# A change to a kernel

A Trainium2 kernel in Tile. Each change is traced through the code before it is run; then its result is given, and at the end why.

## The inputs

From the reference program:

~~~python
D_MODEL = 1024
BATCH = 1
SEQ = 512
DEPTH = 2
GDN_HEADS = 4
GDN_HEAD_DIM = 128
CONV_WIDTH = 4
GDN_CHUNK = 64
DIFF_HEADS = 4
DIFF_QK_DIM = 64
DIFF_V_DIM = 2 * DIFF_QK_DIM
FOX_HEADS = 8
FOX_HEAD_DIM = D_MODEL // FOX_HEADS
D_FF = 4 * D_MODEL
PLE_DIM = 256
ROPE_THETA = 10000.0
Q_BLOCK = 128
EPS = 1e-6
NEG_INF = -1e30
N_EVEN = (DEPTH + 1) // 2
N_ODD = DEPTH // 2
GDN_QK = GDN_HEADS * GDN_HEAD_DIM
GDN_V = GDN_HEADS * GDN_HEAD_DIM
DIFF_Q = DIFF_HEADS * 2 * DIFF_QK_DIM
DIFF_V = DIFF_HEADS * DIFF_V_DIM
EVEN_SPLITS = [3 * GDN_QK, GDN_V, GDN_HEADS, GDN_HEADS, DIFF_Q, DIFF_Q, DIFF_V]
EVEN_IN = sum(EVEN_SPLITS)
EVEN_MIX = GDN_V + DIFF_V
ODD_MIX = FOX_HEADS * FOX_HEAD_DIM
ODD_SPLITS = [ODD_MIX, ODD_MIX, ODD_MIX, ODD_MIX, FOX_HEADS]
ODD_IN = sum(ODD_SPLITS)
kernel_name = 'hybrid_gdn_diffattn_fox_trunk'
_first_inputs = setup_inputs
~~~

The reference program's inputs, by name, type and shape:

~~~text
x: float32 [1, 512, 1024]
p: float32 [2, 1, 512, 256]
positions: int32 [1, 512]
norm_mix: float32 [2, 1024]
norm_mlp: float32 [2, 1024]
norm_final: float32 [1024]
w_in_even: float32 [1, 1024, 3592]
conv_w: float32 [1, 4, 1536]
a_log: float32 [1, 4]
dt_bias: float32 [1, 4]
gdn_norm: float32 [1, 128]
lam_q1: float32 [1, 64]
lam_k1: float32 [1, 64]
lam_q2: float32 [1, 64]
lam_k2: float32 [1, 64]
diff_norm: float32 [1, 128]
w_out_even: float32 [1, 1024, 1024]
w_in_odd: float32 [1, 1024, 4104]
b_forget: float32 [1, 8]
w_out_odd: float32 [1, 1024, 1024]
w_mlp_up: float32 [2, 1024, 4096]
w_mlp_down: float32 [2, 4096, 1024]
w_ple_proj: float32 [2, 256, 1024]
w_ple_gate: float32 [2, 1024, 1024]
~~~

## The kernel

This version passes the check below. Parts that the changes do not touch are left out, as marked.

~~~python
import math
from contextlib import ExitStack
import numpy as np
import concourse.bass as bass
import concourse.tile as tile
from concourse import mybir
from concourse._compat import with_exitstack
F32 = mybir.dt.float32
F32R = mybir.dt.float32r
I32 = mybir.dt.int32
AF = mybir.ActivationFunctionType
ALU = mybir.AluOpType
AX = mybir.AxisListType
PSUM = bass.MemoryType.PSUM
P = 128
T = 512
NT = T // P
D = 1024
KT = D // P
FF = 4096
HA = 4
HB = 4
HC = 8
# ... lines 24 to 28 left out
LAMBDA_INIT = 0.8 - 0.6 * math.exp(-0.3 * 0)
C_Q, C_K, C_V, C_Z, C_BA, C_QB, C_KB, C_VB = 0, 512, 1024, 1536, 2048, 2056, 2568, 3080
# ... lines 31 to 34 left out
TWO_PI = 2.0 * math.pi
def constants():
# ... lines 37 to 39 left out
    blocks = {"ident": row == col, "le": row <= col, "gt": row > col}
# ... lines 41 to 43 left out
    parts = [np.where(v, f(1), f(0)) for v in blocks.values()]
    parts.append(np.where(col <= row, f(0), f(NEG)))
    names = list(blocks) + ["cmask"]
    inv = (np.float64(10000.0) ** (-np.arange(0, 64, 2, dtype=np.float64) / 64)).astype(f)
# ... lines 48 to 52 left out
    parts.append(cols)
    return names, np.ascontiguousarray(np.concatenate(parts, axis=1), dtype=f)
CONST_NAMES, CONST = constants()
# ... lines 56 to 67 stand in the diff
    cp = ctx.enter_context(tc.tile_pool(name="cp", bufs=1))
# ... lines 69 to 75 stand in the diff
        return pmm.tile([P, T], F32, tag="mm", name="mm")
    def aux():
        return pax.tile([P, T], F32, tag="ax", name="ax", bufs=2)
    def aux2():
        return pax.tile([P, T], F32, tag="ax2", name="ax2", bufs=6 - MM)
    def hl():
        t = hlp.tile([P, 2, T], F32R, tag="hl", name="hl")
        return t[:, 0, :], t[:, 1, :]
# ... lines 84 to 89 left out
    def copy_hi(hi, src):
        S.activation(out=hi, in_=src, func=AF.Copy)
    def sub_lo(lo, src, hi):
        V.tensor_tensor(out=lo, in0=src, in1=hi.bitcast(F32), op=ALU.subtract)
    def split(hi, lo, src):
        copy_hi(hi, src)
        sub_lo(lo, src, hi)
# ... lines 97 to 100 left out
    S.activation(out=small(1, "warm"), in_=nhalf[:, 0:1], func=AF.Square)
    gen = cp.tile([P, N_GEN * P], F32, name="gen")
    nc.scalar.dma_start(gen, cst[:, 0:N_GEN * P])
    ident, m_le, m_gt = (gen[:, j * P:(j + 1) * P] for j in range(3))
# ... lines 105 to 108 left out
    rstd_b = cp.tile([P, T], F32, name="rstd_b")
    rstd_c = cp.tile([P, NT], F32, name="rstd_c")
    def wload(src, spans, rows=D, r0=0):
        halves = []
        for half in range(rows // (4 * P)):
            raw = rawp.tile([P, 4, 256], F32, tag="raw", name="raw")
            a = r0 + half * 4 * P
            at = 0
            for c0, n in spans:
                nc.sync.dma_start(
                    raw[:, :, at:at + n], src[a:a + 4 * P, c0:c0 + n].rearrange("(k p) c -> p k c", p=P))
                at += n
            w = whp.tile([P, 2, 4, 256], F32R, tag="whl", name="whl")
            split(w[:, 0], w[:, 1], raw)
            halves.append(w)
        return halves
    def gemm_steps(ps, wh, m, act, korder=range(KT), final=True):
        korder = list(korder)
        for j, kt in enumerate(korder):
            w = wh[kt // 4]
            h = w[:, 0, kt % 4, m * P:(m + 1) * P]
            l = w[:, 1, kt % 4, m * P:(m + 1) * P]
            ah, al = act[kt]
            first, last = j == 0, final and j == len(korder) - 1
# ... lines 133 to 157 stand in the diff
            PE.transpose(ps[:, 16 * i:16 * i + 16], yt[:, i * P:(i + 1) * P], ident[0:16, 0:16])
        pv = ps[:, 0:64].rearrange("p (i c) -> p i c", c=16)
        y = pool.tile([P, NT, 8], F32, name="narrow")
        V.tensor_copy(out=y, in_=pv[:, :, 8:16])
        V.tensor_tensor(out=y, in0=pv[:, :, 0:8], in1=y, op=ALU.add)
        return y
    def rsqrt(dst, ss, w, scale, eps=EPS, big=None, V=V):
        t = small(w, "rs_t")
        V.tensor_scalar(out=t, in0=ss, scalar1=scale, scalar2=eps, op0=ALU.mult, op1=ALU.add)
        if big is None:
            G.tensor_tensor(out=dst, in0=t, in1=nhalf[:, 0:w], op=ALU.pow)
            return
        ok = small(w, "rs_ok")
        V.tensor_scalar(out=ok, in0=t, scalar1=big, scalar2=None, op0=ALU.is_lt)
        V.tensor_scalar(out=t, in0=t, scalar1=big, scalar2=None, op0=ALU.min)
        G.tensor_tensor(out=t, in0=t, in1=nhalf[:, 0:w], op=ALU.pow)
        V.tensor_tensor(out=dst, in0=t, in1=ok, op=ALU.mult)
    def norm_tile(k, nrm, wcol):
        hi, lo = hl()
        w = cols[:, wcol + k:wcol + k + 1]
        S.activation(out=hi, in_=xT[k], func=AF.Copy, scale=w)
        V.scalar_tensor_tensor(out=lo, in0=xT[k], scalar=w, in1=hi.bitcast(F32), op0=ALU.mult, op1=ALU.subtract)
        nrm["act"].append((hi, lo))
        if k == 0:
            S.activation(out=nrm["s"], in_=xT[k], func=AF.Square)
        else:
            q = nrm["pool"].tile([P, T], F32, tag="sq", name="sq", bufs=2)
            S.activation(out=q, in_=xT[k], func=AF.Square)
            G.tensor_tensor(out=nrm["s"], in0=nrm["s"], in1=q, op=ALU.add)
    def norm_begin(pool):
        s = pool.tile([P, T], F32, tag="nrm_s", name="nrm_s", bufs=1)
        return {"s": s, "act": [], "pool": pool}
    def norm_end(nrm):
        ps = aux()
# ... lines 192 to 194 left out
        diag = nrm["pool"].tile([P, T], F32, tag="sq", name="diag", bufs=2)
        V.tensor_tensor(out=v3(diag), in0=mid(ident), in1=rstd_c.broadcast_to([P, NT, P]), op=ALU.mult)
        pb = aux()
        PE.matmul(pb, lhsT=ones, rhs=diag, start=True, stop=True)
        S.activation(out=rstd_b, in_=pb, func=AF.Copy)
        return nrm["act"]
    def add_x(m, ps):
        V.tensor_tensor(out=xT[m], in0=ps, in1=xT[m], op=ALU.add)
    def even_mixer(act, first, wba):
        w_in = I["w_in_even"][0]
        with ExitStack() as es:
            gp = es.enter_context(tc.tile_pool(name="gp", bufs=1))
            def sp(name):
                return gp.tile([P, T], F32, tag="sp", name=name, bufs=10)
            def st_(name):
                return gp.tile([P, T], F32, tag="st", name=name, bufs=4)
            def dtmp(name):
                return gp.tile([P, T], F32, tag="d", name=name, bufs=3)
            def dpt(name):
                return gp.tile([P, T], F32, tag="dp", name=name, bufs=4)
            dp = es.enter_context(tc.tile_pool(name="dp", bufs=1, space=bass.MemoryType.DRAM))
            gmask = gp.tile([P, (N_MASK - 4) * P], F32, name="gmask")
            nc.scalar.dma_start(gmask, cst[:, 3 * P:(N_MASK - 1) * P])
            gm = {n: gmask[:, j * P:(j + 1) * P] for j, n in enumerate(CONST_NAMES[3:-1])}
            wbs = gp.tile([P, KT, 16], F32R, name="wbs")
            split(wbs[:, :, 0:8], wbs[:, :, 8:16], wba)
            par = gp.tile([P, 2, HA], F32, name="par")
            nc.scalar.dma_start(par[:, 0, :], I["a_log"][0:1, :].broadcast_to([P, HA]))
# ... lines 223 to 229 stand in the diff
                V.tensor_tensor(out=y, in0=ba[:, :, HA:], in1=par[:, 1, :].unsqueeze(1).broadcast_to([P, NT, HA]),
                                op=ALU.add)
                g = gp.tile([P, NT, HA], F32, name="g")
                log1pexp(g, y, [P, NT, HA], gp)
                V.scalar_tensor_tensor(out=g, in0=y, scalar=0.0, in1=g, op0=ALU.max, op1=ALU.add)
                ea = gp.tile([P, HA], F32, name="ea")
                S.activation(out=ea, in_=par[:, 0, :], func=AF.Exp)
                V.scalar_tensor_tensor(out=g, in0=g, scalar=-1.0, in1=ea.unsqueeze(1).broadcast_to([P, NT, HA]),
                                       op0=ALU.mult, op1=ALU.mult)
                pc = aux()
                gf = g.rearrange("p i h -> p (i h)")
                PE.matmul(pc[:, 0:16], lhsT=m_le, rhs=gf, start=True, stop=True)
                PE.matmul(pc[:, 16:32], lhsT=ones, rhs=gf, start=True, stop=True)
                cum = gp.tile([P, 2, NT, HA], F32, name="cum")
                V.tensor_copy(out=cum.rearrange("p a i h -> p (a i h)"), in_=pc[:, 0:32])
                eg = gp.tile([P, 3, NT, HA], F32, name="eg")
                V.tensor_tensor(out=eg[:, 2], in0=cum[:, 1], in1=cum[:, 0], op=ALU.subtract)
                S.activation(out=eg[:, 0:2], in_=cum, func=AF.Exp)
                S.activation(out=eg[:, 2], in_=eg[:, 2], func=AF.Exp)
                be = gp.tile([P, NT, HA], F32, name="be")
                V.tensor_tensor(out=be, in0=beta, in1=eg[:, 0], op=ALU.mult)
                dump("g", g)
                dump("beta", beta)
                st.update(beta=beta, g=g, egc=eg[:, 0], egl=eg[:, 1], ekd=eg[:, 2], be=be)
            def conv_tile(ps, j, name):
                y = gp.tile([P, T], F32, tag="qkv", name=name, bufs=12)
                w = [cols[:, R_CONV + 12 * a + j:R_CONV + 12 * a + j + 1] for a in range(4)]
                S.activation(out=y, in_=ps, func=AF.Copy, scale=w[3])
                for a in (2, 1, 0):
                    d = 3 - a
                    V.scalar_tensor_tensor(out=y[:, d:], in0=ps[:, :T - d], scalar=w[a], in1=y[:, d:],
                                           op0=ALU.mult, op1=ALU.add)
                S.activation(out=y, in_=y, func=AF.Silu)
                return y
            def hcol(name, h):
                return st[name][:, :, h]
            def bc(ap):
# ... lines 267 to 274 stand in the diff
                    PE.matmul(pd[:, blk[i]], lhsT=b[:, blk[i]], rhs=m_gt, start=True, stop=True)
                S.activation(out=e, in_=pd, func=AF.Exp)
                pdt = aux()
                PE.matmul(pdt, lhsT=m_gt, rhs=b, start=True, stop=True)
                S.activation(out=et, in_=pdt, func=AF.Exp)
# ... lines 280 to 286 stand in the diff
                sq = st_("sq")
                ss = small(NT, "ssk")
                for i in range(NT):
                    S.activation(out=sq[:, blk[i]], in_=pk[:, blk[i]], func=AF.Square, accum_out=ss[:, i:i + 1])
                rk = small(NT, "rk")
# ... lines 292 to 303 stand in the diff
                V.tensor_tensor(out=e, in0=pg, in1=e, op=ALU.mult)
                dg = st_("dg")
                V.tensor_tensor(out=v3(dg), in0=v3(e), in1=mid(gm["base"]), op=ALU.mult)
                lc = gp.tile([P, NT, BASE], F32, tag="lc", name="lc", bufs=2)
                V.tensor_reduce(out=lc, in_=dg.rearrange("p (i b c) -> p i c b", i=NT, c=BASE), axis=AX.X, op=ALU.add)
                lsc = dp.tile([P // BASE, BASE * NT * BASE], F32, tag="lsc", name="lsc", bufs=2)
                nc.scalar.dma_start(lsc.rearrange("b (r n) -> b r n", r=BASE), lc.rearrange("p i c -> p (i c)"))
                lb = gp.tile([P, BASE, NT, BASE], F32, tag="lb", name="lb", bufs=2)
# ... lines 312 to 318 stand in the diff
                u = sp("u")
                S.activation(out=u, in_=pu, func=AF.Copy)
                pv = aux()
                for i in range(NT):
                    PE.transpose(pv[:, blk[i]], vT[:, blk[i]], ident)
                vb = vT
                V.tensor_tensor(out=v3(vb), in0=v3(pv), in1=bc(hcol("beta", h)), op=ALU.mult)
                pq = aux()
                for i in range(NT):
                    PE.matmul(pq[:, blk[i]], lhsT=kT[:, blk[i]], rhs=qT[:, blk[i]], start=True, stop=True)
                V.tensor_tensor(out=et, in0=pq, in1=et, op=ALU.mult)
                kw, kd = kT, kn
                G.tensor_tensor(out=v3(kw), in0=v3(kn), in1=bc(hcol("be", h)), op=ALU.mult)
# ... lines 332 to 344 stand in the diff
                for c in range(BASE - 1, 0, -1):
# ... lines 346 to 363 stand in the diff
                    py = aux()
                    for i in range(NT):
# ... lines 366 to 372 stand in the diff
                    if lv != LEVELS[-1]:
                        pw = aux()
                        for i in range(NT):
# ... lines 376 to 390 stand in the diff
                    if n:
# ... lines 392 to 398 stand in the diff
                        new = gp.tile([P, P], F32, tag="state", name="state", bufs=4)
                        if n:
                            V.scalar_tensor_tensor(out=new, in0=state, scalar=st["egl"][:, n, h:h + 1], in1=ps[:, 0:P],
# ... lines 402 to 406 left out
                    if n:
                        pr = aux()
                        PE.matmul(pr[:, 0:P], lhsT=qT[:, blk[n]], rhs=state, start=True, stop=True)
                        S.activation(out=o[:, blk[n]], in_=pr[:, 0:P], func=AF.Copy,
                                     scale=st["egc"][:, n, h:h + 1])
                        V.tensor_tensor(out=o[:, blk[n]], in0=po[:, 0:P], in1=o[:, blk[n]], op=ALU.add)
                    else:
# ... lines 414 to 420 stand in the diff
                ss = small(NT, "sso")
                for i in range(NT):
                    S.activation(out=sq[:, blk[i]], in_=o[:, blk[i]], func=AF.Square, accum_out=ss[:, i:i + 1])
# ... lines 424 to 468 stand in the diff
                for m in range(2):
                    ps = acc()
                    yield from gemm_steps(ps, w, m, act)
                    rot = dtmp("rot")
                    for b in range(4):
                        S.activation(out=rot[32 * b:32 * b + 32], in_=ps[32 * (b ^ 1):32 * (b ^ 1) + 32], func=AF.Copy)
                    a = dtmp("a")
# ... lines 476 to 487 stand in the diff
                    ps = acc()
# ... lines 489 to 552 stand in the diff
        V.tensor_tensor(out=a, in0=a, in1=y, op=ALU.min)
        S.activation(out=a, in_=a, func=AF.Exp)
        u = pool.tile(shape, F32, name="l1_u")
        V.tensor_scalar(out=u, in0=a, scalar1=1.0, scalar2=None, op0=ALU.add)
        S.activation(out=dst, in_=u, func=AF.Ln)
        d = pool.tile(shape, F32, name="l1_d")
        V.tensor_scalar(out=d, in0=u, scalar1=-1.0, scalar2=None, op0=ALU.add)
        V.tensor_tensor(out=a, in0=a, in1=d, op=ALU.subtract)
        V.reciprocal(out=u, in_=u)
        V.tensor_tensor(out=a, in0=a, in1=u, op=ALU.mult)
        V.tensor_tensor(out=dst, in0=dst, in1=a, op=ALU.add)
    def lam_col(gp, st_):
        work = st_("lam_w")
        lv = work[:, 0:256].rearrange("p (a c) -> p a c", a=4)
        for j, n in enumerate(("lam_q1", "lam_k1", "lam_q2", "lam_k2")):
            nc.scalar.dma_start(lv[:, j, :], I[n][0:1, :].broadcast_to([P, 64]))
        pr = work[:, 256:384].rearrange("p (a c) -> p a c", a=2)
        V.tensor_tensor(out=pr, in0=lv[:, 0::2, :], in1=lv[:, 1::2, :], op=ALU.mult)
        sm = gp.tile([P, 2], F32, name="lam_sm")
        V.tensor_reduce(out=sm, in_=pr, axis=AX.X, op=ALU.add)
        S.activation(out=sm, in_=sm, func=AF.Exp)
        lam = gp.tile([P, 1], F32, name="lam")
        V.tensor_tensor(out=lam, in0=sm[:, 1:2], in1=sm[:, 0:1], op=ALU.subtract)
        V.tensor_scalar(out=lam, in0=lam, scalar1=-LAMBDA_INIT, scalar2=None, op0=ALU.add)
        return lam
    def rope_tables(gp, st_):
        nf = 32
        posi = gp.tile([P, NT], I32, name="posi")
        nc.scalar.dma_start(posi, I["positions"][0].rearrange("(i p) -> p i", p=P))
        pos = gp.tile([P, NT], F32, name="pos")
        V.tensor_copy(out=pos, in_=posi)
        work = st_("rope").rearrange("p (a i f) -> p a i f", a=4, f=nf)
        ang, k = work[:, 0], work[:, 1]
        V.tensor_tensor(out=ang, in0=pos.broadcast_to([P, NT, nf]),
                        in1=ccol[:, C_INV:C_INV + nf].unsqueeze(1).broadcast_to([P, NT, nf]), op=ALU.mult)
        magic = 1.5 * 2.0 ** 23
        parts = []
        left = TWO_PI
        for bits in (8, 8, 8, 24):
            e = math.floor(math.log2(left)) + 1 - bits
            c = math.floor(left / 2.0 ** e) * 2.0 ** e
            parts.append(c)
            left -= c
        def reduce(dst, a, period, shift):
            V.tensor_scalar(out=k, in0=a, scalar1=1.0 / (TWO_PI * period), scalar2=shift, op0=ALU.mult, op1=ALU.add)
            V.tensor_scalar(out=k, in0=k, scalar1=magic, scalar2=None, op0=ALU.add)
            V.tensor_scalar(out=k, in0=k, scalar1=-magic, scalar2=None, op0=ALU.add)
            for c in parts:
                V.scalar_tensor_tensor(out=dst, in0=k, scalar=-c * period, in1=a, op0=ALU.mult, op1=ALU.add)
                a = dst
        reduce(ang, ang, 4096.0, 0.0)
        res = []
        lim = 3.14159250259
        for name, shift, r in (("cosr", 0.25, work[:, 2]), ("sinr", 0.0, work[:, 3])):
            reduce(r, ang, 1.0, shift)
            if shift:
                V.tensor_scalar(out=r, in0=r, scalar1=math.pi / 2, scalar2=None, op0=ALU.add)
            V.tensor_scalar(out=r, in0=r, scalar1=lim, scalar2=-lim, op0=ALU.min, op1=ALU.max)
            w = st_("rope_w").rearrange("p (i b f) -> p i b f", i=NT, f=nf)
            S.activation(out=r, in_=r, func=AF.Sin)
            for b in range(4):
                V.tensor_scalar(out=w[:, :, b, :], in0=r, scalar1=1.0 if shift or b % 2 else -1.0, scalar2=None,
                                op0=ALU.mult)
            ps = aux()
            for i in range(NT):
                PE.transpose(ps[:, i * P:(i + 1) * P], w[:, i].rearrange("p b f -> p (b f)"), ident)
            t = gp.tile([P, T], F32, name=name)
            S.activation(out=t, in_=ps, func=AF.Copy)
            res.append(t)
        return res
    def scores(ps, n, q, k, rows, i, bias=None):
# ... lines 624 to 627 left out
        PE.matmul(ps[:, 0:n], lhsT=qh[rows, c], rhs=kl[rows, 0:n], start=False, stop=bias is None)
        if bias is not None:
# ... lines 630 to 636 stand in the diff
            for m in range(2):
                ps = aux2()
                scores(ps, max(n, 256), qk[0], qk[1], slice(64 * m, 64 * m + 64), i)
# ... lines 640 to 642 left out
                p = dpt(f"p{m}")
                l = small(1, "l")
                S.activation(out=p[:, 0:n], in_=ps[:, 0:n], func=AF.Exp, scale=0.125, bias=mx, accum_out=l)
                V.reciprocal(out=l, in_=l)
                if m:
                    V.tensor_tensor(out=l, in0=l, in1=lam, op=ALU.mult)
                pr.append(p)
                cf.append(l)
            V.tensor_scalar(out=pr[0][:, 0:n], in0=pr[0][:, 0:n], scalar1=cf[0], scalar2=None, op0=ALU.mult)
            V.scalar_tensor_tensor(out=pr[0][:, 0:n], in0=pr[1][:, 0:n], scalar=cf[1], in1=pr[0][:, 0:n],
                                   op0=ALU.mult, op1=ALU.add)
            return pr[0]
        def values(i, pr):
            n = (i + 1) * P
            pt = aux2()
            for b in range(i + 1):
# ... lines 659 to 677 stand in the diff
        V.scalar_tensor_tensor(out=sq, in0=sq, scalar=1.0 / 256, in1=sq, op0=ALU.mult, op1=ALU.mult)
        ss = small(NT, "dss")
        V.tensor_reduce(out=ss, in_=v3(sq), axis=AX.X, op=ALU.add)
# ... lines 681 to 694 stand in the diff
            wf = fp.tile([P, KT, HC], F32, name="wf")
            nc.scalar.dma_start(wf, w_in[:, 4 * D:4 * D + HC].rearrange("(k p) c -> p k c", p=P))
            wfs = fp.tile([P, KT, 16], F32R, name="wfs")
            split(wfs[:, :, 0:8], wfs[:, :, 8:16], wf)
            bf = fp.tile([P, HC], F32, name="bf")
            nc.scalar.dma_start(bf, I["b_forget"][0:1, :].broadcast_to([P, HC]))
            lf = fp.tile([P, NT, 104], F32, name="lf")
            V.memset(lf, 0.0)
            lhs = [fp.tile([104, T], F32R, name=f"lhs{j}") for j in range(2)]
            rhs = [fp.tile([104, T], F32R, name=f"rhs{j}") for j in range(2)]
            pts = [fp.tile([P, 2, 13, P], F32R, name=f"pt{j}") for j in range(1)]
# ... lines 706 to 710 left out
                V.memset(t[64:104].bitcast(F32), 1.0)
            for t in pts:
# ... lines 713 to 719 stand in the diff
                log1pexp(lp, y, [P, NT, HC], fp)
                V.scalar_tensor_tensor(out=lp, in0=y, scalar=0.0, in1=lp, op0=ALU.min, op1=ALU.subtract)
# ... lines 722 to 729 left out
                ch = fp.tile([104, T], F32R, name="ch")
                S.activation(out=ch, in_=pc[0:104], func=AF.Copy)
                V.tensor_copy(out=call, in_=ch.bitcast(F32))
                for a in (32, 96):
                    V.tensor_tensor(out=call[a:a + HC], in0=pc[a:a + HC], in1=ch[a:a + HC].bitcast(F32),
                                    op=ALU.subtract)
                dump("cum", call)
            forget()
            heads_o = [None] * HC
            def fox_head(h, q, k, vg, gate):
# ... lines 740 to 746 left out
                def probs(i):
# ... lines 748 to 753 left out
                    p = fp.tile([P, T], F32, tag="p", name="p", bufs=3)
# ... lines 755 to 759 left out
                def turned(i, p):
                    pp = aux()
                    for b in range(i + 1):
                        PE.transpose(pp[:, b * P:(b + 1) * P], p[:, b * P:(b + 1) * P], ident)
                    at = slice(i, 4 * i + 1, 3)
                    split(pt2[:, 0, at, :], pt2[:, 1, at, :], v3(pp[:, 0:(i + 1) * P]))
                ps = [probs(0), probs(1)]
                for i in range(NT):
                    turned(i, ps[i])
                    if i + 2 < NT:
                        ps.append(probs(i + 2))
                po = aux()
                for b in range(NT):
# ... lines 773 to 775 left out
                    first, last = b == 0, b == NT - 1
                    PE.matmul(po[:, q0 * P:], lhsT=vh[:, b, :], rhs=ph, start=first, stop=False)
# ... lines 778 to 780 left out
                dump(f"fo{h}", gate)
                hi, lo = hl()
                split(hi, lo, gate)
                heads_o[h] = (hi, lo)
            def project_qk(h):
                w = wload(w_in, [(h * P, P), (D + h * P, P)])
                qk = []
                for m in range(2):
                    ps = acc()
# ... lines 790 to 795 left out
                    qt = fp.tile([P, 2, T], F32R, tag="qk", name="qk", bufs=6)
# ... lines 797 to 799 left out
            def project_v(g):
                w = wload(w_in, [(2 * D + 256 * g, 256)])
                vg = [(fp.tile([P, NT, P], F32R, tag="vh", name="vh", bufs=4),
                       fp.tile([P, NT, P], F32R, tag="vl", name="vl", bufs=4)) for _ in range(2)]
# ... lines 804 to 819 left out
            for g in range(HC // 2):
                qk = [project_qk(2 * g)]
# ... lines 822 to 827 left out
    def out_proj(w, heads, pool, wcol, korder):
        nrm = norm_begin(pool)
        first = not xT
# ... lines 831 to 833 left out
        for c in range(D // 256):
            wh = wload(w, [(256 * c, 256)])
            if first:
                x_in = rawp.tile([P, NT, 256], F32, tag="raw", name="x_in")
# ... lines 838 to 850 left out
    def mlp(layer, act, pool):
        up, down = I["w_mlp_up"][layer], I["w_mlp_down"][layer]
        xs = []
        with tc.tile_pool(name="mp", bufs=1) as mp:
            def up_group(g):
                us = []
                for c in range(4):
                    w = wload(up, [(1024 * g + 256 * c, 256)])
                    for m in range(2):
# ... lines 860 to 865 left out
                        if g % 2 or c == 3:
                            t = mp.tile([P, 2, T], F32R, tag="ul", name="ul", bufs=10)
                            hi, lo = t[:, 0], t[:, 1]
                        else:
                            hi, lo = hl()
# ... lines 871 to 873 left out
            def down_group(g, us):
                for c in range(4):
                    w = wload(down, [(256 * c, 256)], r0=1024 * g)
                    for m in range(2):
# ... lines 878 to 880 left out
                        if g == 3:
                            hi, lo = hl()
# ... lines 883 to 891 left out
    def p_split(layer, pool):
        pr = pool.tile([P, NT, 256], F32, name="pr")
        nc.scalar.dma_start(pr, I["p"][layer, 0].rearrange("(i p) c -> p i c", p=P))
        parts = []
        for kt in range(2):
# ... lines 897 to 903 left out
    def wproj(layer):
        src = I["w_ple_proj"][layer]
        ws = []
        for c in range(2):
            raw = rawp.tile([P, 2, 512], F32, tag="raw", name="raw")
            nc.sync.dma_start(raw, src[:, 512 * c:512 * c + 512].rearrange("(k p) c -> p k c", p=P))
            w = whp.tile([P, 2, 2, 512], F32R, tag="whl", name="whl")
# ... lines 911 to 913 left out
    def ple(layer, xs, pool):
# ... lines 915 to 929 left out
        for c in range(D // 256):
            wh = wload(I["w_ple_gate"][layer], [(256 * c, 256)])
# ... lines 932 to 941 left out
    def ple_last(layer, xs, pool):
# ... lines 943 to 967 left out
        for c in range(D // 256):
            wh = wload(I["w_ple_gate"][layer], [(256 * c, 256)])
# ... lines 970 to 989 left out
    dnorm = cp.tile([P, 1], F32, name="dnorm")
    with tc.tile_pool(name="ip", bufs=1) as ip:
# ... lines 992 to 1002 left out
        for i in range(NT):
            S.activation(out=xn[i], in_=xr[i], func=AF.Square, accum_out=ssx[:, i:i + 1])
            if i == NT - 1:
                wba = cp.tile([P, KT, 8], F32, name="wba")
                nc.sync.dma_start(wba, I["w_in_even"][0][:, C_BA:C_BA + 8].rearrange("(k p) c -> p k c", p=P))
                first = wload(I["w_in_even"][0], [(C_Q, P), (C_K, P)])
# ... lines 1009 to 1011 left out
        ps = aux()
        PE.transpose(ps[:, 0:R_ALL], rows, ident[0:R_ALL, 0:R_ALL])
        V.tensor_copy(out=cols, in_=ps[:, 0:R_ALL])
        V.tensor_scalar(out=dnorm, in0=cols[:, R_DIFF:R_DIFF + 1], scalar1=1.0 - LAMBDA_INIT, scalar2=None,
                        op0=ALU.mult)
# ... lines 1017 to 1019 left out
        for k in range(KT):
# ... lines 1021 to 1023 left out
            hi, lo = hl()
# ... lines 1025 to 1028 left out
    for layer in range(2):
        if layer == 0:
            heads = even_mixer(act, first, wba)
            w, korder = I["w_out_even"][0], [4, 5, 6, 7, 0, 1, 2, 3]
        else:
            heads = odd_mixer(act, None)
            w, korder = I["w_out_odd"][0], range(KT)
        if layer == 0:
            xp = ctx.enter_context(tc.tile_pool(name="xp", bufs=1))
        with tc.tile_pool(name=f"np{layer}", bufs=1) as npool:
# ... lines 1039 to 1046 left out
        with tc.tile_pool(name=f"lp{layer}", bufs=1) as lpool:
# ... lines 1048 to 1072 left out
~~~

## The check

Each version is built for the chip and then run in the instruction-level simulator with its race detector on. The run must end, and the outputs must be finite and agree with the reference within bounds. A version can fail by a data race, a semaphore race, a deadlock, NaN or inf, wrong values, a read of memory that it has not written, or a refusal by the build. The simulator fills memory that was never written with NaN and refuses most reads of bytes that still belong to an earlier tile. Tile gives a tile its slot at its first write; tiles of one tag take their slots in the order in which the code first writes them, while other ready work may be reordered; a deadlock over slots is found when the kernel is built.

## Change 1, to the kernel above

~~~diff
--- before.py
+++ after.py
@@ -56,12 +56,25 @@
 N_MASK = len(CONST_NAMES)
 N_GEN = 3
 MM = 3
+LAT = 1.0
 URGENT = 2000
 TCARGS = {}
+class Tensor:
+    def __init__(self, tc):
+        self.tc, self.ordered, self.time = tc, False, 0.0
+    def note(self, ins, ap):
+        if self.ordered:
+            self.tc.keep_in_program_order(ins)
+            self.time += math.prod(ap.shape[1:]) * (1 if ap.dtype == F32R else 2) / 2400
+        return ins
+    def matmul(self, out, lhsT, rhs, start, stop):
+        return self.note(self.tc.nc.tensor.matmul(out, lhsT=lhsT, rhs=rhs, start=start, stop=stop), rhs)
+    def transpose(self, out, in_, ident):
+        return self.note(self.tc.nc.tensor.transpose(out, in_, ident), out)
 @with_exitstack
 def trunk(ctx: ExitStack, tc: tile.TileContext, I, cst, out, dbg=None):
     nc = tc.nc
-    V, S, G, PE = nc.vector, nc.scalar, nc.gpsimd, nc.tensor
+    V, S, G, PE = nc.vector, nc.scalar, nc.gpsimd, Tensor(tc)
     def dump(name, ap):
         if dbg and name in dbg:
             G.dma_start(dbg[name], ap.bitcast(F32) if ap.dtype == F32R else ap)
@@ -69,7 +82,7 @@
     smp = ctx.enter_context(tc.tile_pool(name="smp", bufs=10))
     rawp = ctx.enter_context(tc.tile_pool(name="rawp", bufs=3))
     whp = ctx.enter_context(tc.tile_pool(name="whp", bufs=3))
-    hlp = ctx.enter_context(tc.tile_pool(name="hlp", bufs=14))
+    hlp = ctx.enter_context(tc.tile_pool(name="hlp", bufs=16))
     pmm = ctx.enter_context(tc.tile_pool(name="pmm", bufs=MM, space=PSUM))
     pax = ctx.enter_context(tc.tile_pool(name="pax", bufs=1, space=PSUM))
     def acc():
@@ -133,25 +146,29 @@
             PE.matmul(ps, lhsT=h, rhs=ah, start=first, stop=False)
             PE.matmul(ps, lhsT=l, rhs=ah, start=False, stop=False)
             PE.matmul(ps, lhsT=h, rhs=al, start=False, stop=last)
-            if j == len(korder) // 2 - 1:
-                yield
+            yield
     def gemm(*args):
         for _ in gemm_steps(*args):
             pass
-    def gemm_tok(ps, wh, act, i):
+    def gemm_tok_steps(ps, wh, act, i):
         for kt in range(KT):
             w = wh[kt // 4]
             ah, al = (a[:, i * P:(i + 1) * P] for a in act[kt])
             PE.matmul(ps, lhsT=ah, rhs=w[:, 0, kt % 4, :], start=kt == 0, stop=False)
             PE.matmul(ps, lhsT=ah, rhs=w[:, 1, kt % 4, :], start=False, stop=False)
             PE.matmul(ps, lhsT=al, rhs=w[:, 0, kt % 4, :], start=False, stop=kt == KT - 1)
-    def narrow(ws, act, pool):
+            if kt % 2:
+                yield
+    def gemm_tok(*args):
+        for _ in gemm_tok_steps(*args):
+            pass
+    def narrow(ws, act, pool, tag, bufs):
         ps = aux()
         for kt in range(KT):
             ah, al = act[kt]
             PE.matmul(ps[0:16], lhsT=ws[:, kt, :], rhs=ah, start=kt == 0, stop=False)
             PE.matmul(ps[0:8], lhsT=ws[:, kt, 0:8], rhs=al, start=False, stop=kt == KT - 1)
-        yt = pool.tile([16, T], F32, name="narrow_t")
+        yt = pool.tile([P, T], F32, tag=tag, name="narrow_t", bufs=bufs)[0:16]
         S.activation(out=yt, in_=ps[0:16], func=AF.Copy)
         ps = aux()
         for i in range(NT):
@@ -223,7 +240,7 @@
             nc.scalar.dma_start(par[:, 1, :], I["dt_bias"][0:1, :].broadcast_to([P, HA]))
             st = {}
             def gates():
-                ba = narrow(wbs, act, gp)
+                ba = narrow(wbs, act, gp, "st", 4)
                 beta = gp.tile([P, NT, HA], F32, name="beta")
                 S.activation(out=beta, in_=ba[:, :, 0:HA], func=AF.Sigmoid)
                 y = gp.tile([P, NT, HA], F32, name="y")
@@ -267,8 +284,11 @@
                 return ap.broadcast_to([P, NT, P])
             def gdn_head(h, qT, kT, vT):
                 blk = [slice(i * P, (i + 1) * P) for i in range(NT)]
+                while h >= 2 and len(done) < 2:
+                    yield 2.0
                 b = st_("b")
                 G.tensor_tensor(out=v3(b), in0=mid(m_le), in1=bc(hcol("g", h)), op=ALU.mult)
+                yield 1.5
                 e, et = sp("e"), sp("et")
                 pd = aux()
                 for i in range(NT):
@@ -280,7 +300,6 @@
                 G.tensor_tensor(out=v3(e), in0=v3(e), in1=mid(m_gt), op=ALU.mult)
                 G.tensor_tensor(out=v3(e), in0=v3(e), in1=bc(hcol("beta", h)), op=ALU.mult)
                 G.tensor_tensor(out=v3(et), in0=v3(et), in1=mid(m_le), op=ALU.mult)
-                yield
                 pk = aux()
                 for i in range(NT):
                     PE.transpose(pk[:, blk[i]], kT[:, blk[i]], ident)
@@ -292,12 +311,12 @@
                 rsqrt(rk, ss, NT, 1.0)
                 kn = sp("kn")
                 V.tensor_tensor(out=v3(kn), in0=v3(pk), in1=bc(rk), op=ALU.mult)
-                yield
+                yield 5.5
                 pkt = aux()
                 for i in range(NT):
                     PE.transpose(pkt[:, blk[i]], kn[:, blk[i]], ident)
                 S.activation(out=kT, in_=pkt, func=AF.Copy)
-                yield
+                yield 1.4
                 pg = aux()
                 for i in range(NT):
                     PE.matmul(pg[:, blk[i]], lhsT=kT[:, blk[i]], rhs=kT[:, blk[i]], start=True, stop=True)
@@ -312,7 +331,7 @@
                 for a in range(P // BASE):
                     nc.scalar.dma_start(lb[a * BASE:(a + 1) * BASE].rearrange("p r i c -> p (r i c)"),
                                         lsc[a:a + 1, :].broadcast_to([BASE, BASE * NT * BASE]))
-                yield
+                yield 1.6
                 pu = aux()
                 for i in range(NT):
                     PE.transpose(pu[:, blk[i]], e[:, blk[i]], ident)
@@ -332,13 +351,13 @@
                 G.tensor_tensor(out=v3(kd), in0=v3(kn), in1=bc(hcol("ekd", h)), op=ALU.mult)
                 sq = st_("sqq")
                 S.activation(out=sq, in_=qT, func=AF.Square)
+                yield 1.2
                 pn = aux()
                 for i in range(NT):
                     PE.matmul(pn[:, i:i + 1], lhsT=sq[:, blk[i]], rhs=ones[:, 0:1], start=True, stop=True)
                 rq = gp.tile([P, NT], F32, tag="rq", name="rq", bufs=HA)
                 rsqrt(rq, pn[:, 0:NT], NT, 1.0)
                 V.tensor_scalar(out=rq, in0=rq, scalar1=P ** -0.5, scalar2=None, op0=ALU.mult)
-                yield
                 xc = gp.tile([P, NT, BASE], F32, tag="xc", name="xc", bufs=2)
                 V.tensor_copy(out=xc, in_=ccol[:, C_EYE:C_EYE + BASE].unsqueeze(1).broadcast_to([P, NT, BASE]))
                 tmp = gp.tile([P, NT, BASE], F32, tag="xt", name="xt", bufs=2)
@@ -346,18 +365,17 @@
                     V.tensor_tensor(out=tmp[:, :, 0:c], in0=lb[:, c, :, 0:c],
                                     in1=xc[:, :, c].broadcast_to([P, NT, c]), op=ALU.mult)
                     V.tensor_tensor(out=xc[:, :, 0:c], in0=xc[:, :, 0:c], in1=tmp[:, :, 0:c], op=ALU.subtract)
-                    yield "fine"
                 x = e
                 for i in range(NT):
                     V.tensor_tensor(out=x[:, blk[i]].rearrange("p (b c) -> p b c", c=BASE),
                                     in0=xc[:, i, :].unsqueeze(1).broadcast_to([P, P // BASE, BASE]),
                                     in1=gm["base"].rearrange("p (b c) -> p b c", c=BASE), op=ALU.mult)
+                yield 18.0
                 z = sp("z")
                 pz = aux()
                 for i in range(NT):
                     PE.transpose(pz[:, blk[i]], x[:, blk[i]], ident)
                 S.activation(out=z, in_=pz, func=AF.Copy)
-                yield
                 for lv in LEVELS:
                     ub = st_("ub")
                     G.tensor_tensor(out=v3(ub), in0=v3(u), in1=mid(gm[f"mu{lv}"]), op=ALU.mult)
@@ -366,7 +384,7 @@
                         PE.matmul(py[:, blk[i]], lhsT=ub[:, blk[i]], rhs=x[:, blk[i]], start=True, stop=True)
                     y = st_("yy")
                     S.activation(out=y, in_=py, func=AF.Copy)
-                    yield
+                    yield 1.3
                     pt = aux()
                     for i in range(NT):
                         PE.matmul(pt[:, blk[i]], lhsT=y[:, blk[i]], rhs=z[:, blk[i]], start=True, stop=True)
@@ -376,15 +394,15 @@
                             PE.matmul(pw[:, blk[i]], lhsT=z[:, blk[i]], rhs=y[:, blk[i]], start=True, stop=True)
                         V.tensor_tensor(out=x, in0=x, in1=pw, op=ALU.subtract)
                     V.tensor_tensor(out=z, in0=z, in1=pt, op=ALU.subtract)
-                    yield
+                    yield 2.2
                 pwt = aux()
                 for i in range(1, NT):
                     PE.matmul(pwt[:, blk[i]], lhsT=kw[:, blk[i]], rhs=z[:, blk[i]], start=True, stop=True)
-                wT = st_("wT")
+                wT = e
                 S.activation(out=wT[:, P:], in_=pwt[:, P:], func=AF.Copy, scale=-1.0)
                 o = u
                 state = None
-                yield
+                yield 1.2
                 for n in range(NT):
                     pn = aux()
                     PE.matmul(pn[:, 0:P], lhsT=z[:, blk[n]], rhs=vb[:, blk[n]], start=True, stop=n == 0)
@@ -392,7 +410,7 @@
                         PE.matmul(pn[:, 0:P], lhsT=wT[:, blk[n]], rhs=state, start=False, stop=True)
                     vn = gp.tile([P, P], F32, tag="vn", name="vn", bufs=2)
                     S.activation(out=vn, in_=pn[:, 0:P], func=AF.Copy)
-                    yield
+                    yield 1.0
                     if n < NT - 1:
                         ps = aux()
                         PE.matmul(ps[:, 0:P], lhsT=kd[:, blk[n]], rhs=vn, start=True, stop=True)
@@ -414,7 +432,7 @@
                         V.tensor_copy(out=o[:, blk[n]], in_=po[:, 0:P])
                     if n < NT - 1:
                         state = new
-                    yield
+                        yield 1.0
                 V.tensor_tensor(out=v3(o), in0=v3(o), in1=bc(rq), op=ALU.mult)
                 dump(f"go{h}", o)
                 sq = st_("sqo")
@@ -424,45 +442,34 @@
                 ro = small(NT, "ro")
                 rsqrt(ro, ss, NT, 1.0 / P)
                 V.tensor_tensor(out=v3(o), in0=v3(o), in1=bc(ro), op=ALU.mult)
-                yield
+                yield 7.0
                 pt = aux()
                 for i in range(NT):
                     PE.transpose(pt[:, blk[i]], o[:, blk[i]], ident)
                 S.activation(out=qT, in_=pt, func=AF.Copy, scale=cols[:, R_GDN:R_GDN + 1])
-            vt, lam, rope = [], [], []
-            def diff_values():
-                vt.extend(t for _ in range(2) for t in hl())
-                for c in range(2):
-                    w = wload(w_in, [(C_VB + 256 * c, 256)])
-                    for i in range(NT):
-                        ps = acc()
-                        gemm_tok(ps[:, 0:256], w, act, i)
-                        S.activation(out=vt[i][:, 256 * c:256 * c + 256].bitcast(F32), in_=ps[:, 0:256], func=AF.Copy)
-                        yield
-            gates()
-            rope.extend(rope_tables(gp, st_))
-            lam.append(lam_col(gp, st_))
-            heads_a, heads_b = [], []
+                done.append(h)
+            def diff_values(c):
+                w = wload(w_in, [(C_VB + 256 * c, 256)])
+                for i in range(NT):
+                    ps = acc()
+                    yield from gemm_tok_steps(ps[:, 0:256], w, act, i)
+                    S.activation(out=vt[i][:, 256 * c:256 * c + 256].bitcast(F32), in_=ps[:, 0:256], func=AF.Copy)
             def project_a(h):
                 c = h * P
                 tiles = []
-                w1 = wload(w_in, [(C_Q + c, P), (C_K + c, P)]) if h else first
+                w = wload(w_in, [(C_Q + c, P), (C_K + c, P)]) if h else first
                 for m in range(2):
                     ps = acc()
-                    yield from gemm_steps(ps, w1, m, act)
+                    yield from gemm_steps(ps, w, m, act)
                     tiles.append(conv_tile(ps, 4 * m + h, "qk"[m] + "T"))
-                    yield
                 if h % 2 == 0:
                     st["wv"] = wload(w_in, [(C_V + c, 2 * P)])
                 ps = acc()
                 yield from gemm_steps(ps, st["wv"], h % 2, act)
                 tiles.append(conv_tile(ps, 8 + h, "vT"))
-                dump(f"qT{h}", tiles[0])
                 heads_a.append(tiles[0])
-                gens.append(gdn_head(h, *tiles))
-                yield
+                spawn(gdn_head(h, *tiles), 4.0)
             def project_b(h):
-                cosr, sinr = rope
                 c = h * P
                 w = wload(w_in, [(C_QB + c, P), (C_KB + c, P)])
                 qk = []
@@ -476,12 +483,10 @@
                     V.tensor_tensor(out=a, in0=ps, in1=cosr, op=ALU.mult)
                     G.tensor_tensor(out=rot, in0=rot, in1=sinr, op=ALU.mult)
                     V.tensor_tensor(out=a, in0=a, in1=rot, op=ALU.add)
-                    dump(f"dqk{m}{h}", a)
                     hi, lo = hl()
                     split(hi, lo, a)
                     qk.append((hi, lo))
-                    yield
-                qks[h] = qk
+                qks[h] = qk, PE.time + 4.0 * LAT
             def project_z(c):
                 w = wload(w_in, [(C_Z + 256 * c, 256)])
                 for m in range(2):
@@ -489,64 +494,55 @@
                     yield from gemm_steps(ps, w, m, act)
                     t = dtmp("zt")
                     S.activation(out=t, in_=ps, func=AF.Silu)
-                    while len(done) <= 2 * c + m:
-                        yield
                     V.tensor_tensor(out=t, in0=t, in1=heads_a[2 * c + m], op=ALU.mult)
-                    dump(f"oa{2 * c + m}", t)
                     hi, lo = hl()
                     split(hi, lo, t)
-                    heads_o.append((hi, lo))
-                    yield
-            def projections():
-                yield from diff_values()
-                yield from project_b(0)
-                for h in range(2, HA):
-                    yield from project_a(h)
-                for h in range(1, HB):
-                    yield from project_b(h)
-                for c in range(2):
-                    yield from project_z(c)
+                    heads_o[2 * c + m] = (hi, lo)
             def heads_of_b():
+                outs = []
                 for h in range(HB):
                     while h not in qks:
-                        yield
-                    yield from diff_head(h, qks[h], vt, lam[0], gp, dpt, heads_b)
-            def step(g, n=1):
-                for _ in range(n):
-                    with ExitStack() as urgent:
-                        if g is hb:
-                            urgent.enter_context(tc.high_priority(offset=URGENT))
-                        if next(g, "end") == "end":
-                            return False
-                return True
-            def rounds(pair, *others):
-                pair = list(pair)
-                while pair:
-                    turn = list(pair)
-                    while turn:
-                        for g in list(turn):
-                            with tc.high_priority(offset=URGENT):
-                                r = next(g, "end")
-                            if r != "fine":
-                                turn.remove(g)
-                            if r == "end":
-                                pair.remove(g)
-                                done.append(g)
-                    for g, n in others:
-                        step(g, n)
-            gens, qks, done, heads_o = [], {}, [], []
-            for h in range(2):
-                for _ in project_a(h):
-                    pass
-            fill, hb = projections(), heads_of_b()
-            rounds(gens[0:2], (fill, 1), (hb, 1))
-            while len(gens) < HA:
-                step(fill)
-            rounds(gens[2:4], (fill, 1), (hb, 2))
-            more = True
-            while more:
-                more = step(fill) | step(hb, 2)
-            return heads_o + heads_b
+                        yield 1.0
+                    qk, ready = qks[h]
+                    while PE.time < ready:
+                        yield 0.5
+                    yield from diff_head(h, qk, vt, lam, gp, dpt, outs)
+                    done_b.append(h)
+                for h, o in enumerate(outs):
+                    hi, lo = hl()
+                    split(hi, lo, o)
+                    heads_o[HA + h] = (hi, lo)
+            def spawn(g, after):
+                chains.append([PE.time + after * LAT, g])
+            PE.ordered = True
+            chains, done, done_b, qks, heads_a, heads_o = [], [], [], {}, [], [None] * (HA + HB)
+            always = lambda: True
+            gates()
+            cosr, sinr = rope_tables(gp, st_)
+            lam = lam_col(gp, st_)
+            vt = [t for _ in range(2) for t in hl()]
+            chains.append([0.0, heads_of_b()])
+            fill = [(always, project_a(0)), (always, project_a(1)), (always, diff_values(0)), (always, diff_values(1)),
+                    (always, project_b(0)), (always, project_a(2)), (always, project_a(3))]
+            fill += [(lambda h=h: len(done_b) >= h - 1, project_b(h)) for h in range(1, HB)]
+            fill += [(lambda: len(done) >= 2, project_z(0)), (lambda: len(done) == HA and len(done_b) >= 3, project_z(1))]
+            while chains or fill:
+                due = [c for c in chains if c[0] <= PE.time]
+                free = [f for f in fill if f[0]()]
+                if due:
+                    c = min(due, key=lambda c: c[0])
+                    wait = next(c[1], None)
+                    if wait is None:
+                        chains.remove(c)
+                    else:
+                        c[0] = PE.time + wait * LAT
+                elif free:
+                    if next(free[0][1], "end") == "end":
+                        fill.remove(free[0])
+                else:
+                    PE.time = min(c[0] for c in chains)
+            PE.ordered = False
+            return heads_o
     def log1pexp(dst, y, shape, pool):
         a = pool.tile(shape, F32, name="l1_a")
         V.tensor_scalar(out=a, in0=y, scalar1=-1.0, scalar2=None, op0=ALU.mult)
@@ -630,7 +626,7 @@
             PE.matmul(ps[:, 0:n], lhsT=bias[0][:, c], rhs=bias[1][:, 0:n], start=False, stop=True)
         V.tensor_tensor(out=ps[:, c], in0=ps[:, c], in1=cmask, op=ALU.add)
     def diff_head(h, qk, vt, lam, gp, dpt, heads):
-        o = gp.tile([P, T], F32, tag="do", name="do", bufs=2)
+        o = gp.tile([P, T], F32, tag="do", name="do", bufs=4)
         def probs(i):
             n = (i + 1) * P
             pr, cf = [], []
@@ -659,19 +655,18 @@
                 PE.transpose(pt[:, b * P:(b + 1) * P], pr[:, b * P:(b + 1) * P], ident)
             at = dpt("at")
             S.activation(out=at[:, 0:n], in_=pt[:, 0:n], func=AF.Copy)
+            yield 1.2
             po = aux2()
             for b in range(i + 1):
                 PE.matmul(po[:, 0:P], lhsT=at[:, b * P:(b + 1) * P],
                           rhs=vt[b][:, h * P:(h + 1) * P].bitcast(F32), start=b == 0, stop=b == i)
             S.activation(out=o[:, i * P:(i + 1) * P], in_=po[:, 0:P], func=AF.Copy)
         pr = probs(0)
-        yield
         for i in range(NT):
             nxt = probs(i + 1) if i + 1 < NT else None
-            yield
-            values(i, pr)
+            yield 6.0
+            yield from values(i, pr)
             pr = nxt
-            yield
         dump(f"do{h}", o)
         sq = dpt("dsq")
         V.tensor_scalar(out=sq, in0=o, scalar1=ROOT_MAX, scalar2=-ROOT_MAX, op0=ALU.min, op1=ALU.max)
@@ -681,14 +676,12 @@
         r = small(NT, "dr")
         rsqrt(r, ss, NT, 256.0 / P, big=FMAX / P)
         V.tensor_tensor(out=v3(o), in0=v3(o), in1=r.broadcast_to([P, NT, P]), op=ALU.mult)
+        yield 7.0
         pt = aux2()
         for i in range(NT):
             PE.transpose(pt[:, i * P:(i + 1) * P], o[:, i * P:(i + 1) * P], ident)
-        hi, lo = hl()
-        w = dnorm[:, 0:1]
-        S.activation(out=hi, in_=pt, func=AF.Copy, scale=w)
-        V.scalar_tensor_tensor(out=lo, in0=pt, scalar=w, in1=hi.bitcast(F32), op0=ALU.mult, op1=ALU.subtract)
-        heads.append((hi, lo))
+        S.activation(out=o, in_=pt, func=AF.Copy, scale=dnorm[:, 0:1])
+        heads.append(o)
     def odd_mixer(act, npool):
         w_in = I["w_in_odd"][0]
         with tc.tile_pool(name="fp", bufs=1) as fp:
@@ -713,7 +706,7 @@
                 V.memset(t[:, :, 11, :].bitcast(F32), 0.0)
             call = fp.tile([104, T], F32, name="call")
             def forget():
-                y = narrow(wfs, act, fp)
+                y = narrow(wfs, act, fp, "t", 2)
                 V.tensor_tensor(out=y, in0=y, in1=rstd_c.broadcast_to([P, NT, HC]), op=ALU.mult)
                 V.tensor_tensor(out=y, in0=y, in1=bf.unsqueeze(1).broadcast_to([P, NT, HC]), op=ALU.add)
                 lp = fp.tile([P, NT, HC], F32, name="flp")
~~~

### Trace

1. The diff, in its order.
 - New `Tensor` wrapper for `PE`. While `ordered` is true, each matmul or transpose goes to `keep_in_program_order` and adds to `time`.
 - `hlp` goes from 14 to 16 slots of 4 KiB.
 - `gemm_steps` yields after each `kt`; `gemm_tok_steps` yields every second `kt`.
 - `narrow_t` becomes a `[P, T]` tile under tag `st` (4 bufs) or `t` (2 bufs), sliced to 16 rows.
 - `gdn_head` yields numeric delays, holds `sqq` over a yield, sets `wT = e`, and ends with `done.append(h)`.
 - `project_a`, `project_b`, `project_z` and `diff_values` run from a `fill` list, and the chains by `PE.time`. `PE.ordered` is true for that whole region.
 - `do` goes from 2 to 4 bufs. `diff_head` appends the raw `o`, and the hi/lo split moves to the end of `heads_of_b`.
 - `whp` (3 slots), `rawp` (3), `mm` (3), `ax` (2) and `ax2` (3) keep their counts.

2. Wrapper. Printed calls fit `matmul(out, lhsT, rhs, start, stop)` and `transpose(out, in_, ident)`. The instruction is still built by `tc.nc.tensor`, so operands and PSUM targets are unchanged. The body of `keep_in_program_order` is not printed; its name and the `ordered` flag say that PE instructions stay in the order of the code.

3. `narrow_t`. `S.activation(out=yt, in_=ps[0:16])` writes all 16 rows and 512 columns, and the transposes read `yt[:, i * P:(i + 1) * P]` with `ident[0:16, 0:16]`. Only written rows are read. Tag `st` has one live tile at that point. Tag `t` elsewhere in `fp` is in left-out lines. No unwritten read is visible.

4. `wT = e`. Does anything still need `x`, which is the same `e`? The last reader of `x` is the `py` matmul of the last level, since `lv != LEVELS[-1]` skips the update. After the levels, `pwt` reads `kw` and `z`. `wT[:, P:]` is then written, and block n is read only for n = 1, 2, 3. The write follows the `py` read through Tile's tracked dependencies. The alias holds.

5. `sp` and `st` counts. A GDN head holds `e`, `et`, `kn`, `u`, `z`: 5 tiles, and two heads make 10 of 10. Heads 2 and 3 spin on `len(done) < 2` before touching `sp`, and `done.append(h)` comes after the last read of `o`. For `st`, one head can hold `yy` over a yield while the other holds `ub` or `yy`: 2 of 4. `sqq` over its yield counts one. `qkv` is 4 * 3 = 12 of 12. In code order these never exceed the slots.

6. `hlp`, 16 slots. `act` is 8 and `vt` 2. `project_b(h)` needs `len(done_b) >= h - 1`, so at most two heads of `qk` are live, 4 tiles: 14. `project_z(0)` adds 2: 16. `project_z(1)` needs `len(done_b) >= 3`, so one `qk` head remains: 8 + 2 + 2 + 4 = 16. At the four output splits `vt` and `qk` are finished: 8 + 4 + 4 = 16. It fits exactly.

7. `do`. Four heads append `o` and all four are read at the end; bufs is 4. `heads_o[HA + h]` puts the B heads at 4 to 7, which matches `korder` [4, 5, 6, 7, 0, ...]. The scale `dnorm` is applied once, then split. The values agree with the old split of the scaled data.

8. Weight tiles. `wload` with rows = 1024 loops `1024 // 512` = 2 times, and each trip takes one `whl` tile, so one load is 2 tiles in a pool of 3. In `project_a(0)`, `w = first` is f0, f1. Its q and k gemms read both. Then `st["wv"] = wload(...)` makes wv0, wv1, and the v gemm with m = 0 reads them.
 In `project_a(1)`, `w = wload(...)` makes w0, w1, and `h % 2 == 0` is false, so the v gemm reads the old `st["wv"]` with m = 1. Between the load and that gemm, wv0, wv1, w0 and w1 are all needed: 4 tiles in 3 slots.

9. Why can 4 in 3 pass without the change? First writes come in code order: wv0, wv1, w0, w1. With w0 in the third slot, the scheduler could issue the kt 0 to 3 steps of q and k from w0. It could also issue the whole v gemm from wv0, wv1, since the three accumulators have `mm` slots. Either route frees a slot for w1. That needs PE work later in the code to pass q's kt = 4. Before the change nothing forbade that.

10. The same place with `PE.ordered = True`, which is set before any `fill` item runs.
 - f0, f1 are freed after the k gemm of head 0. wv0, wv1 and w0 then hold the three slots.
 - PE order for head 1 is q kt 0..7, k kt 0..7, then v kt 0..7. q kt 0, 1, 2, 3 read w0 and can issue.
 - q kt = 4 does `w = wh[kt // 4]`, that is w1. Its first write, `copy_hi`, needs a slot.
 - Release of w0 needs k kt = 3, which follows q kt = 4.
 - Release of wv0 needs v kt = 3 of head 1, also after q kt = 4. Release of wv1 needs v kt = 7.
 So w1 waits for a release, every release waits for a PE instruction behind q kt = 4, and q kt = 4 waits for w1.

11. Can interleaving open the cycle? Chains may insert GDN or diff work between the yields, but none of it reads `whl` tiles. `fill` items 0 and 1 are `always` and taken at `free[0]`, so `project_a(1)` runs whole before `diff_values(0)`. The order q, k, v inside it is fixed by the generator. The priority of ACT or DVE work does not add a slot. The same pattern returns at `project_a(3)`, since `wv` from head 2 is held over its load. `project_z(0)` interrupted by `project_b` may also hold two loads.

12. Space. `hlp` adds 8 KiB, `do` 4 KiB, and the lost `narrow_t` gives back 2 KiB in `gp`. Several pools have left-out tiles, so no total can be formed. PSUM stays at 3 + 2 + 3 = 8 banks.

13. Weighing. The aliases, the `hlp` count and the moved split close. The cycle over the third `whl` slot is met on every schedule, because PE order is pinned and first writes of one tag are in code order. Slot deadlocks are found while the kernel is built, ahead of any value or race. The forecast is a deadlock at the second half of head 1's q/k weights; the one reservation is the unprinted strength of `keep_in_program_order`.

Verdict before the run: it deadlocks (chance of passing: 21 in 100).

### Result

The version deadlocked.

~~~text
DeadlockException: Deadlock detected!
Tile xc_1955 (needed by I-1956, InstTensorCopy from kernel.py::362) is waiting for a slot of tag 'xc' (without tag= or offset=, a tile's tag is its name) of pool 'gp' (bufs=2); all of that tag's slots are held by xc_710, xc_994.
Tile whl_492 (needed by I-493, InstActivation from kernel.py::104) is waiting for a slot of tag 'whl' (without tag= or offset=, a tile's tag is its name) of pool 'whp' (bufs=3); all of that tag's slots are held by whl_444, whl_449, whl_486.
Tile raw_865 (needed by I-866, InstDMACopy from kernel.py::131) is waiting for a slot of tag 'raw' (without tag= or offset=, a tile's tag is its name) of pool 'rawp' (bufs=3); all of that tag's slots are held by raw_489, raw_648, raw_653.
If the tiles on a line above must be live at the same time, raise bufs= for their tag or give some of them another tag.
  line 1062, in kernel: with tile.TileContext(nc) as tc:
~~~

## Trying a fix

Step 10 found it: `whl_444` and `whl_449` are wv0 and wv1, `whl_486` is w0, and `whl_492` is w1. Both v gemms must precede head 1's load. Step 11's preemption of `project_z(0)` needs the same limit, so a started fill item stays first; neither costs space.

~~~diff
--- before.py
+++ after.py
@@ -464,8 +464,10 @@
                     tiles.append(conv_tile(ps, 4 * m + h, "qk"[m] + "T"))
                 if h % 2 == 0:
-                    st["wv"] = wload(w_in, [(C_V + c, 2 * P)])
-                ps = acc()
-                yield from gemm_steps(ps, st["wv"], h % 2, act)
-                tiles.append(conv_tile(ps, 8 + h, "vT"))
+                    wv = wload(w_in, [(C_V + c, 2 * P)])
+                    for m in range(2):
+                        ps = acc()
+                        yield from gemm_steps(ps, wv, m, act)
+                        st[f"vT{m}"] = conv_tile(ps, 8 + h + m, "vT")
+                tiles.append(st[f"vT{h % 2}"])
                 heads_a.append(tiles[0])
                 spawn(gdn_head(h, *tiles), 4.0)
@@ -538,6 +540,8 @@
                         c[0] = PE.time + wait * LAT
                 elif free:
-                    if next(free[0][1], "end") == "end":
-                        fill.remove(free[0])
+                    f = free[0]
+                    fill.remove(f)
+                    if next(f[1], "end") != "end":
+                        fill.insert(0, f)
                 else:
                     PE.time = min(c[0] for c in chains)
~~~

Each load's two `whl` tiles are now last read before the next load's first PE read, so three slots suffice. The early vT stays within the 12 `qkv` slots, and `hl` still peaks at 16. The `xc` and `raw` waits should vanish with the PE stall. No pool grows, but the total space of change 1 and the left-out lines remain unchecked, which is the main risk. Chance of passing: 77 in 100.

The patched version passed the check.

The pass confirms that the `whl` wait is gone and the version fits in space; it was not run on a chip. The patch cures the fault. "must precede head 1's load" is too strong: a fourth slot would also remove that wait. Given up: head 0's chain starts after both v gemms, and `project_b` no longer interrupts `project_z(0)`. That second hunk, not tested alone, is unproven.

## Why change 1 failed

With PE work pinned to code order, the tiles of a tag whose release waits for PE work must fit in `bufs` when counted in that order. At q kt = 4 of head 1, wv0, wv1, w0 and w1 were four in three slots. The rule follows from the stated order of first writes within a tag; the pinning rests on `keep_in_program_order`, whose body is not printed. Before the change, PE work was not pinned, so later matmuls could go first and free a slot.

On a chip. The build stops while the instructions are being ordered, so no program exists and nothing reaches a chip.

The trace in hindsight. Steps 8 to 10 decided it, and they hold. Step 2 guessed from its name what `keep_in_program_order` does; the result supports that guess. Step 3 rested on left-out lines for tag `t`. Step 11 named two further places, and the patched version removes both: the `project_a(3)` pattern and the `project_z(0)` interrupted by `project_b`. The patched version keeps the aliases, slot counts and PSUM pools of steps 3 to 7 and 12, and it passed. That agrees with those steps without proving each count.

To carry over. When a change pins one engine's instructions to program order, recount in that order each tag whose slots are freed by that engine's work, in any pool: a tile held across a later tile of its tag, such as `st["wv"]` across the q/k load, must fit in `bufs` together with it, without later work of that engine going first.
